# A change to a kernel

A Trainium2 kernel in raw Bass. Each change is traced through the code before it is run; then its result is given, and at the end why.

## The inputs

From the reference program:

~~~python
D_MODEL = 1024
BATCH = 1
SEQ = 1024
DEPTH = 2
DEC_BATCH = 8
DEC_SEQ = 4
PAST_LEN = 1024
PAGE_SIZE = 128
MIX_WIDTH = D_MODEL
M_HEADS = 4
M_DV = (MIX_WIDTH // 2) // M_HEADS
M_DK = M_DV // 2
M_WIDTH = M_HEADS * M_DV
M_CHUNK = 64
GATE_CAP = 15.0
A_HEADS = 4
A_NOPE = 128
A_ROPE = 64
A_DV = (MIX_WIDTH - M_WIDTH) // A_HEADS
A_WIDTH = A_HEADS * A_DV
Q_RANK = 384
KV_RANK = 256
LAT_DIM = KV_RANK + A_ROPE
ROPE_THETA = 10000.0
Q_BLOCK = 128
D_FF = 2816
CONV_W = 3
PLE_DIM = 256
EPS = 1e-6
IN_SIZES = (M_HEADS * M_DK, M_HEADS * M_DK, M_WIDTH, M_WIDTH, M_HEADS, M_HEADS, Q_RANK, KV_RANK, A_ROPE)
kernel_name = 'hymba_mlstm_mla_convffn_step'
~~~

The reference program's inputs, by name, type and shape:

~~~text
x_prompt: float32 [1, 1024, 1024]
x_sample: float32 [8, 4, 1024]
p_prompt: float32 [2, 1, 1024, 256]
p_sample: float32 [2, 8, 4, 256]
cache_mla: float32 [2, 80, 128, 320]
state_mlstm_C: float32 [2, 8, 4, 64, 128]
state_mlstm_n: float32 [2, 8, 4, 64]
state_mlstm_m: float32 [2, 8, 4]
state_ffn_conv: float32 [2, 8, 2, 5632]
page_table: int32 [8, 8]
norm_mix: float32 [2, 1024]
w_in: float32 [2, 1024, 2248]
m_gate_bias: float32 [2, 2, 4]
m_norm: float32 [2, 4, 128]
mla_q_norm: float32 [2, 384]
mla_w_uq: float32 [2, 384, 768]
mla_kv_norm: float32 [2, 256]
mla_w_uk: float32 [2, 256, 4, 128]
mla_w_uv: float32 [2, 256, 4, 128]
w_out: float32 [2, 1024, 1024]
norm_ffn: float32 [2, 1024]
ffn_w_up: float32 [2, 1024, 5632]
ffn_conv: float32 [2, 3, 5632]
ffn_conv_b: float32 [2, 5632]
ffn_w_down: float32 [2, 2816, 1024]
ple_norm: float32 [2, 1024]
ple_w_gate: float32 [2, 1024, 1024]
ple_w_proj: float32 [2, 256, 1024]
final_norm: float32 [1024]
~~~

## The kernel

This version passes the check below. Parts that the changes do not touch are left out, as marked.

~~~python
import contextlib
import math
from contextlib import ExitStack
import numpy as np
import concourse.bass as bass
from concourse import mybir
F32 = mybir.dt.float32
F32R = mybir.dt.float32r
I32 = mybir.dt.int32
ALU = mybir.AluOpType
ACT = mybir.ActivationFunctionType
AXX = mybir.AxisListType.X
P = 128
D_MODEL, SEQ, DEPTH = 1024, 1024, 2
DEC_BATCH, DEC_SEQ, PAGE, N_PAGES = 8, 4, 128, 8
M_HEADS, M_DK, M_DV = 4, 64, 128
A_HEADS, A_NOPE, A_ROPE, A_DV = 4, 128, 64, 128
Q_RANK, KV_RANK = 384, 256
# ... lines 19 to 21 left out
NS = DEC_BATCH * DEC_SEQ
NT = SEQ + NS
NC = 3
CH = NT // NC
TT = SEQ // P + 1
NTP = TT * P
JW = 2048
# ... lines 29 to 33 left out
KW, VW = KV_RANK + RW, KV_RANK
MW = KW + VW
PW = N_PAGES * MW
C_ID, C_PERM, C_ONE, C_ST, C_QK, C_SEL = 0, P, 2 * P, 3 * P, 4 * P, 5 * P
# ... lines 38 to 45 left out
V_CB = V_CW + 2 * FT * CONV_W
# ... lines 47 to 49 left out
M_KR = M_CKV + 2 * NT
M_CATM = M_KR + NT
M_CATA = M_CATM + 4 * NT
M_QR = M_CATA + 4 * NT
# ... lines 54 to 57 left out
M_V = M_CQ + 3 * NT
# ... lines 59 to 62 left out
M_CQH = M_SSQ + 4 * TT + 4
M_UQ = M_CQH + 3 * NT
M_CS = M_UQ + 2 * 768 + 4 * 768
M_SQ = M_CS + 2 * NT
M_KROT = M_SQ + 2304
# ... lines 68 to 74 left out
    def at(self, word, name, shape, dt=F32):
        assert word % 8 == 0 and word + math.prod(shape[1:]) <= SLAB, name
        return self.nc.alloc_sbuf_tensor_at(name, shape, dt, offset=self.base + 4 * word)
# ... lines 78 to 107 left out
    ph = Phase(nc, names)
# ... lines 109 to 111 left out
class Chain:
    def __init__(self, eng, sem, base=0):
        self.eng, self.sem, self.base, self.n = eng, sem, base, 0
    def __call__(self, instruction):
        self.n += 1
        instruction.then_inc(self.sem, 1)
        self.eng.wait_ge(self.sem, self.base + self.n)
RING = dict(stage_loaded=2, hi_made=1, lo_made=1)
class WeightRing:
    def __init__(self, take, ph, name, slots=2, stages=None, width=JW, take_parts=None):
        self.ph = ph
# ... lines 123 to 126 left out
    def load(self, sp, j, src, width, slot=None, half=None, free=None):
# ... lines 128 to 133 left out
    def hi(self, act, j, width, used=None, slot=None, half=None, dst=None):
        slot = j % 2 if slot is None else slot
        half = j // self.stages if half is None else half
        staged = slot % self.stages
        act.wait_ge(self.ph["stage_loaded"][staged], (half + 1) * 16)
        if used is not None:
            act.wait_ge(*used)
        dst = self.parts[:, slot] if dst is None else dst
        act.activation(dst[:, 0, 0:width], self.stage[:, staged, 0:width], ACT.Copy).then_inc(self.ph["hi_made"], 1)
    def lo(self, dve, j, width, slot=None, dst=None):
        slot = j % 2 if slot is None else slot
        dve.wait_ge(self.ph["hi_made"], j + 1)
        dst = self.parts[:, slot] if dst is None else dst
        dve.tensor_tensor(dst[:, 1, 0:width], self.stage[:, slot % self.stages, 0:width], dst[:, 0, 0:width].bitcast(F32),
                          ALU.subtract).then_inc(self.ph["lo_made"], 1)
# ... lines 149 to 155 left out
        self.cos_sin = op["cos_sin"]
# ... lines 157 to 176 left out
        self.lat_out = op["lat_out"]
# ... lines 178 to 181 left out
def ds1(i):
    return bass.ds(i, 1)
def chunk(c):
    return slice(c * CH, (c + 1) * CH)
NORM = dict(sum_made=1, rt_made=1, rb_made=1, spread_done=1, spread_made=1, hf_made=1, nhi_made=1, nlo_made=1)
def token_tile(c):
    at = c * P if c < TT - 1 else NT - P
    return slice(at, at + P)
class Norm:
    def __init__(self, take, ph, core, name, source, scaled_to, gain, out=None):
        self.ph, self.core, self.source, self.scaled_to = ph, core, source, scaled_to
        self.gain, self.out = gain, out
        self.columns = take(f"{name}_norm_columns", [P, 2, TT])
    def sums(self, pe):
        for c in range(TT):
            mm = pe.matmul(self.core.psum[:, 0, c:c + 1], self.core.norm[:, token_tile(c)],
                           self.core.ones[:, 0:1], start=(c == 0), stop=True, skip_group_check=True)
        mm.then_inc(self.ph["sum_made"], 1)
# ... lines 200 to 206 left out
    def spread(self, pe):
        pe.wait_ge(self.ph["rb_made"], 1)
        for c in range(TT):
            tr = pe.transpose(self.core.psum[:, 1 + c // 4, c % 4 * P:(c % 4 + 1) * P],
# ... lines 211 to 213 left out
    def keep(self, act):
        for i in range(3):
            act.wait_ge(self.ph["spread_done"], i + 1)
            src = self.core.psum[:, 1 + i, :] if i < 2 else self.core.psum[:, 3, P - NS:P]
            dst = self.core.norm[:, 512 * i:512 * (i + 1)] if i < 2 else self.core.norm[:, SEQ:NT]
            act.activation(dst, src, ACT.Copy).then_inc(self.ph["spread_made"], 1)
    def scale(self, dve, k):
        dve.scalar_tensor_tensor(self.scaled_to(k), self.source(k), self.gain[:, k:k + 1], self.core.norm[:],
                                 ALU.mult, ALU.mult).then_inc(self.ph["hf_made"], 1)
# ... lines 223 to 230 left out
class Squares:
    def __init__(self, take, ph, core, name):
        self.ph, self.core = ph, core
        self.sq = take(f"{name}_squares", [P, 2, CH])
    def square(self, act, X, g):
# ... lines 236 to 238 left out
        dst = self.core.norm[:, chunk(c)] if t == 0 else self.sq[:, g % 2, :]
        act.activation(dst, X[:, t, chunk(c)], ACT.Square).then_inc(self.ph["sq_made"], 1)
    def add(self, dve, g):
# ... lines 242 to 248 left out
def first_squares(nc, core):
    with ExitStack() as st:
        take = core.slab.bump(0)
        X = take("x_first", [P, KX, NT])
        ph, block = st.enter_context(phase(nc, **SQUARES, x_loaded=KX, x_stored=KX))
        squares = Squares(take, ph, core, "first")
# ... lines 255 to 277 left out
        ph, block = st.enter_context(phase(nc, **NORM, x_loaded=KX, y_stored=KX))
        norm = Norm(take, ph, core, "final_norm", lambda k: X[:, k, :], lambda k: X[:, k, :], gain)
# ... lines 280 to 303 left out
def first_job(pe, ph, ps, W, H, split, groups=2 * NC):
# ... lines 305 to 315 left out
MIX_TILES = [("last", 0), ("og", 0)], [("k", 0)], [("v", 0)], [("v", 1)], [("q", 0), ("q", 1)], \
# ... lines 317 to 326 left out
def mix_projection(nc, core, mem):
    l = core.l
    ckv, kr, cq, qT, kTM, vTM = mem.ckv, mem.kr, mem.cq, mem.qT, mem.kTM, mem.vTM
    rows, cwc, hS, ssq = mem.rows, mem.cwc, mem.hS, mem.ssq
# ... lines 331 to 334 left out
    JOBS = len(MIX_TILES)
    MIXED = START[5]
    B_D, B_A, B_S, B_KT, B_UPD, B_NUM = 3, 4, 5, 7, 7, 3
    with ExitStack() as st:
# ... lines 339 to 346 left out
        def view(at, n, pattern=None, rows_=P, **sizes):
# ... lines 348 to 353 left out
        kT = view(512, 512, "p (b h n) -> p b h n", b=2, h=2)
# ... lines 355 to 361 left out
        ig, lf, b_, m_ = (cq[0:4, i, :] if i < 3 else ckv[0:4, 0, :] for i in range(4))
        reset = ckv[0:4, 1, :]
        ph, block = st.enter_context(phase(
            nc, **RING, **NORM, mm_done=1, bank_free=1, og_stored=2, ones_made=1, x_loaded=XS,
# ... lines 366 to 372 stand in the diff
        ps = core.psum
        def bank(g):
            return g if g < 8 else (g - 8) % NB
# ... lines 376 to 378 left out
        def _(sp):
            def weights(j):
                ring.load(sp, j, core.w_in[ds1(l), j].rearrange("l p n -> (l p) n"), JW)
# ... lines 382 to 385 left out
            def out_gate(n):
                t, c = n // NC, n % NC
                g = next(g for g, (_, _, kind, tile, c_) in enumerate(GROUPS) if (kind, tile, c_) == ("og", t, c))
                sp.wait_ge(ph["bank_free"], g + 1)
                sp.dma_start(core.og_dram[:, t, chunk(c)], og[:, n % 2, :]).then_inc(ph["og_stored"][n % 2], 16)
# ... lines 391 to 395 left out
            sp.dma_start(m0[:], core.m_in[ds1(l)].rearrange("l h b -> (l h) b")).then_inc(ph["gates_loaded"], 16)
# ... lines 397 to 429 left out
        def _(dve):
# ... lines 431 to 502 left out
            def outputs(c):
# ... lines 504 to 513 left out
                for i in range(2):
                    dve.tensor_tensor(vTM[:, c, i::2, 0:M_DV], num[:, i, :, 0:M_DV],
                                      den[:, 1, i::2].unsqueeze(2).to_broadcast([P, 2, M_DV]),
                                      ALU.mult).then_inc(ph["h_made"], 1)
                dve.wait_ge(ph["qa_made"], 3 * (c + 1))
                for h in range(M_HEADS):
                    s = state[part(h), h // 2, :]
                    dve.scalar_tensor_tensor(s, s, last[part(h), c % 2, h:h + 1],
                                             ps[part(h), B_UPD, (h // 2) * DV1:(h // 2 + 1) * DV1],
                                             ALU.mult, ALU.add).then_inc(ph["state_made"], 1)
# ... lines 524 to 533 left out
            ring.lo(dve, 1, JW)
            gates_first()
            ring.lo(dve, 2, JW)
            gates_rest()
            core.gate_steps = gate_step.n
            ring.lo(dve, 3, JW)
            ring.lo(dve, 4, JW)
            gate_columns()
# ... lines 542 to 550 stand in the diff
        @block.scalar
        def _(act):
            n_og = 0
            def evacuate(g):
# ... lines 555 to 557 left out
                src = ps[:, bank(g), 0:CH]
                if kind == "last":
                    act.activation(gates[:, 0, chunk(c)], src[64:68], ACT.Copy)
                    act.activation(gates[:, 1, chunk(c)], src[96:100], ACT.Copy)
                    act.activation(kr[64:128, chunk(c)], src[0:64], ACT.Copy)
                    act.activation(kr[0:64, chunk(c)], src[0:64], ACT.Copy).then_inc(ph["bank_free"], 1)
                elif kind in TOKEN_MAJOR:
                    to, fro = (slice(0, P), slice(0, P)) if c < TT - 1 else (slice(0, NS), slice(P - NS, P))
                    src = ps[fro, bank(g), 0:256]
                    if kind == "k":
                        act.activation(kTM[to, c, :], src, ACT.Copy, scale=M_DK ** -0.5)\
                           .then_inc(ph["bank_free"], 1)
                    else:
                        act.activation(vTM[to, c, 2 * t:2 * t + 2, 0:M_DV],
                                       src.rearrange("p (h n) -> p h n", h=2), ACT.Copy)\
                           .then_inc(ph["bank_free"], 1)
                elif kind == "og":
                    if n_og >= 2:
                        act.wait_ge(ph["og_stored"][n_og % 2], 16 * (n_og // 2))
                    act.activation(og[:, n_og % 2, :], src, ACT.Copy).then_inc(ph["bank_free"], 1)
                    n_og += 1
                else:
                    dst = (qT if kind == "q" else cq if kind == "cq" else ckv)[:, t, chunk(c)]
                    act.activation(dst, src, ACT.Copy).then_inc(ph["bank_free"], 1)
# ... lines 582 to 585 left out
            def gate_logs():
# ... lines 587 to 589 left out
                act.activation(gates[:, 1, :], gates[:, 1, :], ACT.Exp, scale=-GATE_CAP).then_inc(ph["gate_act"], 1)
# ... lines 591 to 593 left out
            def gate_exps():
# ... lines 595 to 598 left out
                act.activation(cwr[64:68, 0:NT], m_, ACT.Exp, scale=-1.0).then_inc(ph["gate_act"], 1)
            def decays(c):
# ... lines 601 to 603 left out
                act.activation(kT[:, c % 2], ps[:, B_KT, 0:256].rearrange("p (h n) -> p h n", h=2),
                               ACT.Copy).then_inc(ph["kT_made"], 1)
                act.wait_ge(ph["dm_made"], c + 1)
                for h in range(M_HEADS):
                    ac = act.activation(dm[:, c % 2, h, :], dm[:, c % 2, h, :], ACT.Exp,
                                        bias=cwc[:, c, h:h + 1])
                ac.then_inc(ph["decay_made"], 1)
            def squares(c):
                act.wait_ge(ph["h_made"], 2 * (c + 1))
                for h in range(M_HEADS):
                    if c or h:
# ... lines 615 to 620 stand in the diff
            for k in range(KX):
                norm.high(act, k)
                if k == 4:
                    ring.hi(act, 1, JW)
# ... lines 625 to 629 left out
                    gate_exps()
            act.wait_ge(ph["state_zeroed"], 2)
            act.wait_ge(ph["cwc_made"], 2)
# ... lines 633 to 638 stand in the diff
        @block.tensor
        def _(pe):
            def dense(g):
                j, i, kind, t, c = GROUPS[g]
                if g in START:
                    pe.wait_ge(ph["lo_made"], j + 1)
                if g >= 8:
                    pe.wait_ge(ph["bank_free"], evacuated_before(g))
                W = ring.parts[:, j % 2]
# ... lines 648 to 658 left out
            def gate_columns():
                pe.wait_ge(ph["gate_act"], 6)
                pe.wait_ge(ph["bank_free"], 8)
                for c in range(TT):
                    tr = pe.transpose(ps[:, B_D + c // 5, (c % 5) * 96:(c % 5) * 96 + 96],
                                      cwr[:, c * P:(c + 1) * P], core.ident[0:96, 0:96])
                    if c in (4, 8):
                        tr.then_inc(ph["gate_tr"], 1)
            def spread(c):
# ... lines 668 to 678 left out
                for hp in range(2):
                    tr = pe.transpose(ps[:, B_KT, hp * P:(hp + 1) * P], kTM[:, c, hp * P:(hp + 1) * P],
# ... lines 681 to 712 left out
            pe.wait_ge(ph["lo_made"], 1)
# ... lines 714 to 728 left out
def mla_prepare(nc, core, mem):
    l = core.l
    at = core.slab.at
    C = SEQ // P
    ckv, kr, cq, qT, kTM, vTM = mem.ckv, mem.kr, mem.cq, mem.qT, mem.kTM, mem.vTM
    rows, cwc, hS, ssq = mem.rows, mem.cwc, mem.hS, mem.ssq
    catm, qn, qr, kn, vt = mem.cat, mem.qn, mem.qr, mem.kn, mem.vt
    latp = at(M_CATA, "lat_parts", [P, 2, 2, NT], F32R)
    cqh = at(M_CQH, "cq_high", [P, 3, NT], F32R)
    cql = at(M_CQ, "cq_low", [P, 3, NT], F32R)
    qrot = at(M_CQH, "q_rotated", [P, 2, NT])
    krot = at(M_KROT, "k_rotated", [P, NT])
# ... lines 741 to 749 stand in the diff
    kw = take("ks_weighted", [NS, 256])
    kT = take("ks_T", [P, 2, NS])
    dm = take("ds_in", [NS, 4, NS])
# ... lines 753 to 758 left out
    kwb = at(M_SQ, "ks_by_sequence", [NS, DEC_BATCH, 256])
    ukv = at(M_SQ, "ukv_stage", [P, JW])
    ukvp = at(M_V, "ukv_parts", [P, 2, JW], F32R)
# ... lines 762 to 769 stand in the diff
    ps = core.psum
# ... lines 771 to 777 stand in the diff
            state_made=1, sq_step=1, state_stored=1))
        ring = WeightRing(core.slab.bump(M_UQ), ph, "mla_queries", width=W)
        tok = slice(SEQ, NT)
        tiles = [(cq[:, i, :], V_QN + i, 0, cqh[:, i, :], cql[:, i, :]) for i in range(3)] + \
                [(ckv[:, i, :], V_KVN + i, 1, latp[:, 0, i, :], latp[:, 1, i, :]) for i in range(2)]
        def heads_of(c):
            return vTM[:, c, :, 0:M_DV] if c < C else hS[:]
        @block.sync
# ... lines 786 to 839 stand in the diff
        def _(pe):
            def spread():
                for i, base in ((0, 0), (1, 32)):
                    for h in range(M_HEADS):
                        pe.matmul(ps[:, B_A if i else B_ROW, h * NS:(h + 1) * NS],
# ... lines 845 to 855 stand in the diff
                for h in range(M_HEADS):
                    mm = pe.matmul(ps[0:NS, B_S + h % 2, (h // 2) * NS:(h // 2 + 1) * NS], kT[part(h), h // 2, :],
                                   qT[part(h), h // 2, tok], start=True, stop=True)
# ... lines 859 to 865 stand in the diff
                for c in range(TT):
                    out = ps[:, RB[i] + c // 4, c % 4 * P:(c % 4 + 1) * P] if c < TT - 1 else \
                        ps[:, TAIL[i][0], TAIL[i][1]:TAIL[i][1] + P]
                    tr = pe.transpose(out, rt[:, 1, i, c:c + 1].to_broadcast([P, P]), core.ident)
                tr.then_inc(ph["rb_done"], 1)
            def numerator(h):
                if h == 0:
                    pe.wait_ge(ph["c0_loaded"], 16)
                    pe.wait_ge(ph["step"], 9)
                out = ps[0:NS, B_S + h % 2, NUM_ + (h // 2) * DV1:NUM_ + (h // 2 + 1) * DV1]
                pe.matmul(out, sd[:, h, :], vTM[0:NS, C, h, :], start=True, stop=False)
                for b in range(DEC_BATCH):
                    mm = pe.matmul(out, qab[part(h), h // 2, b, :], c0[part(h), b, h // 2, :],
                                   start=False, stop=(b == DEC_BATCH - 1))
                if h == M_HEADS - 1:
                    mm.then_inc(ph["num_done"], 1)
            def update(b):
# ... lines 883 to 885 left out
                if b >= 2:
                    pe.wait_ge(ph["state_made"], M_HEADS * (b - 1))
# ... lines 888 to 905 left out
            def expand(e):
                n = UQ + e
                bank_wait(n)
                for k in range(2):
# ... lines 910 to 914 left out
                    else:
                        t = e - KN
                        w = [ukvp[:, i, 1024 + k * 512:1024 + (k + 1) * 512] for i in range(2)]
# ... lines 918 to 920 left out
            def heads_turned(c):
                pe.wait_ge(ph["hn_made"], c + 1)
                if c < 2:
                    pe.wait_ge(ph["scaled"], 5)
                else:
                    pe.wait_ge(ph["cat_made"], c - 1)
# ... lines 927 to 947 stand in the diff
            for k in range(3):
                pe.wait_ge(ph["alo_made"], k + 1)
                for n in range(NC):
                    queries(n, k)
            for n in range(UQ):
                if n >= NC:
                    if n % 6 == 0:
                        pe.wait_ge(ph["lo_made"], n // 6 + 1)
                    bank_wait(n)
                    for k in range(3):
                        queries(n, k)
                if 3 <= n < 3 + TT:
# ... lines 960 to 980 stand in the diff
                g = core.vec[:, gain:gain + 1]
                halves = src[:, 0:SEQ].rearrange("p (b n) -> p b n", b=2)
                dve.scalar_tensor_tensor(halves, halves, g, ps[:, RB[which]:RB[which] + 2, :], ALU.mult, ALU.mult)
                dve.scalar_tensor_tensor(src[:, SEQ:NT], src[:, SEQ:NT], g,
                                         ps[:, TAIL[which][0], TAIL[which][1] + P - NS:TAIL[which][1] + P],
                                         ALU.mult, ALU.mult)\
                   .then_inc(ph["scaled"], 1)
            def low(i):
                src, _, _, hi, lo = tiles[i]
                dve.wait_ge(ph["ahi_made"], i + 1)
                dve.tensor_tensor(lo, src, hi.bitcast(F32), ALU.subtract).then_inc(ph["alo_made"], 1)
            def state(b):
                dve.wait_ge(ph["upd_done"], b + 1)
                for h in range(M_HEADS):
                    s = c0[part(h), b, h // 2, :]
                    dve.scalar_tensor_tensor(s, s, last[part(h), h, b:b + 1],
                                             ps[part(h), B_S + b % 2, NUM_ + (h // 2) * DV1:NUM_ + (h // 2 + 1) * DV1],
                                             ALU.mult, ALU.add).then_inc(ph["state_made"], 1)
            def gated(c):
                n = P if c < C else NS
                dve.wait_ge(ph["otr_done"], c + 1)
                if c == 0:
                    dve.wait_ge(ph["og_made"], M_HEADS)
                for h in range(M_HEADS):
                    col = slice(c * P, c * P + n)
                    op = dve.scalar_tensor_tensor(catm[:, h, col], ps[:, B_OUT + c % 2, h * P:h * P + n],
# ... lines 1007 to 1020 stand in the diff
            a = ps[:, B_A, 0:4 * NS].rearrange("p (h n) -> p h n", h=4)
            for i in range(2):
                step(dve.tensor_tensor(qa[part(i)], a[part(i), i::2, :], qT[part(i), :, tok], ALU.mult))
            step(dve.tensor_copy(last[:], a[:, :, DEC_SEQ - 1::DEC_SEQ]))
            own = core.const[:, C_OWN:C_OWN + DEC_BATCH * NS].rearrange("p (b t) -> p b t", b=DEC_BATCH)
# ... lines 1026 to 1048 stand in the diff
            low(1)
            low(2)
            dve.wait_ge(ph["num_done"], 1)
            num = ps[0:NS, B_S:B_S + 2, NUM_:NUM_ + 2 * DV1].rearrange("p b (h n) -> p b h n", h=2)
            em = cwc[0:NS, C, 64:68].rearrange("p (h b) -> p b h", b=2)
            d = den[:, 0, :].rearrange("p (h b) -> p b h", b=2)
            step(dve.scalar_tensor_tensor(d, num[:, :, :, M_DV], -1.0, em, ALU.mult, ALU.max))
            step(dve.tensor_tensor(d, num[:, :, :, M_DV], d, ALU.max))
            step(dve.reciprocal(den[:, 1, :], den[:, 0, :]))
# ... lines 1058 to 1067 left out
            for c in range(C):
# ... lines 1069 to 1071 left out
                if c == 3:
                    ring.lo(dve, 2, W)
                if c == 4:
                    dve.wait_ge(ph["hrt_made"], 2)
                    dve.reciprocal(hrt[:, 1, 4 * C:4 * TT], hrt[:, 0, 4 * C:4 * TT]).then_inc(ph["hrs_made"], 1)
            gated(C)
# ... lines 1078 to 1085 stand in the diff
                if t == 0:
                    dve.wait_ge(ph["state_stored"], 16)
                dve.tensor_copy(vt[:, t, :], ps[:, n % NB, :]).then_inc(ph["vt_made"], 1)
        @block.scalar
        def _(act):
            def evacuate(n):
                act.wait_ge(ph["mm_done"], n + 1)
                if n < UQ:
                    t, c = n // NC, n % NC
                    dst = qr[:, t, chunk(c)] if t < 2 else qn[:, t - 2, chunk(c)]
                    act.activation(dst, ps[:, n % NB, 0:CH], ACT.Copy).then_inc(ph["bank_free"], 1)
                else:
                    e = n - UQ
                    act.activation(kn[:, e // 2, e % 2 * 512:(e % 2 + 1) * 512], ps[:, n % NB, :], ACT.Copy)\
                       .then_inc(ph["bank_free"], 1)
            def high(i):
# ... lines 1102 to 1129 stand in the diff
                    if n == 0:
                        act.wait_ge(ph["og_loaded"], 16)
                    act.activation(og[:, n, :], og[:, n, :], ACT.Sigmoid).then_inc(ph["og_made"], 1)
                if n == 5:
                    ring.hi(act, 2, W, (ph["mm_done"], 6))
                    act.wait_ge(ph["step"], 14)
                    for h in range(M_HEADS):
                        if h:
                            act.wait_ge(ph["sq_step"], h)
                        act.activation(junk[:], hS[0:NS, h, :], ACT.Square,
                                       accum_out=ssq[0:NS, 4 * C + h:4 * C + h + 1]).then_inc(ph["sq_step"], 1)
# ... lines 1141 to 1149 stand in the diff
def load_pages(sp, core, b, dst, loaded, keys=True, values=True):
    ids = [sp.value_load(core.page_ids[0:1, b * N_PAGES + j:b * N_PAGES + j + 1], min_val=0,
                         max_val=core.n_pool - 1) for j in range(N_PAGES)]
    lo, hi = 0 if keys else KW, MW if values else KW
    for j, page in enumerate(ids):
        src = core.cache[ds1(core.l), ds1(page), :, lo:hi].rearrange("l g p n -> (l g p) n")
        sp.dma_start(dst[:, j * MW + lo:j * MW + hi], src).then_inc(loaded, 16)
def mla_prompt(nc, core, kr, qn, qr, kn, vt, cat, pages):
    with ExitStack() as st:
# ... lines 1159 to 1162 left out
        ph, block = st.enter_context(phase(
            nc, s_done=1, masked=1, max_step=1, neg_made=1,
            exp_done=1, rec_step=1, p_made=1, tr_done=1, pt_made=1, o_done=1, o_used=1, pages_loaded=1))
        ps = core.psum
# ... lines 1167 to 1176 left out
        def _(pe):
# ... lines 1178 to 1199 left out
            for n in range(len(blocks)):
# ... lines 1201 to 1205 left out
                for m, (_, j0, j1) in enumerate(groups[n]):
# ... lines 1207 to 1209 left out
                    for j in range(j0, j1):
                        tr = pe.transpose(ps[:, 4 + q % 2, (j - j0) * P:(j - j0 + 1) * P],
# ... lines 1212 to 1272 left out
def mla_sample(nc, core, ckv, kr, qn, qr, cat, pages):
    l = core.l
    RQ = 32
    with ExitStack() as st:
# ... lines 1277 to 1293 left out
        ph, block = st.enter_context(phase(
            nc, w_loaded=1, pages_loaded=5, latents_loaded=3, zeroed=1, ql_done=1, q_made=1,
            new_done=1, new_made=1, s_done=1, stepd=1, exp_done=1, tr_done=1, pt_made=1, o_done=1,
            o_made=1, oT_done=1, oT_made=1, ha_done=1, ha_made=1))
        ps = core.psum
# ... lines 1299 to 1315 left out
        def _(pe):
# ... lines 1317 to 1322 left out
            for r in range(2):
                tr = pe.transpose(ps[:, 6, r * P:(r + 1) * P], ckv[:, r, NT - P:NT], core.ident)
            tr.then_inc(ph["new_done"], 1)
            pe.wait_ge(ph["q_made"], 16)
            for gr in range(2):
                SB = 3 * gr
# ... lines 1329 to 1342 left out
                for k in range(3):
                    for q in range(4):
                        src = ckv[:, k, SEQ:NT] if k < 2 else kr[:, SEQ:NT]
# ... lines 1346 to 1354 left out
                for j in range(N_PAGES):
                    tr = pe.transpose(ps[:, 6 + j // 4, (j % 4) * P:(j % 4 + 1) * P],
# ... lines 1357 to 1372 left out
                for r in range(2):
                    tr = pe.transpose(ps[:, SB + 2, r * P:(r + 1) * P], o[:, r * P:(r + 1) * P], core.ident)
# ... lines 1375 to 1383 left out
        def _(act):
# ... lines 1385 to 1398 left out
            for gr in range(2):
                SB = 3 * gr
# ... lines 1401 to 1420 left out
        def _(dve):
            step = Chain(dve, ph["stepd"])
            for gr in range(2):
                SB = 3 * gr
# ... lines 1425 to 1444 left out
        ph, block = st.enter_context(phase(nc, **RING, **SQUARES, x_loaded=1, chi_made=1, clo_made=1, mm_done=1,
                                           x_made=1))
        take = core.slab.bump(M_QR, X_AT)
        catp = Halves(*(take(f"heads_{part_}", [P, KX, NT], F32R) for part_ in ("high", "low")))
        squares = Squares(take, ph, core, "out_projection")
        ring = WeightRing(take, ph, "out_projection")
        ps = core.psum
# ... lines 1452 to 1525 left out
        ph, block = st.enter_context(phase(
            nc, **RING, **NORM, **SQUARES, hist_loaded=1, zeroed=1, mm_done=1, u_free=1, x_made=1, conv_step=1,
            tail_made=1, silu_made=1, g_made=1, ghi_made=1, glo_made=1, tail_stored=1))
        ring = WeightRing(sb, ph, "conv_ffn")
        squares = Squares(sb, ph, core, "conv_ffn")
        norm = Norm(sb, ph, core, "conv_ffn", lambda k: X[:, k, :], lambda k: t[:, k % 2, :],
                    core.vec[:, V_FFN:V_FFN + KX], H)
        ps = core.psum
# ... lines 1534 to 1747 left out
def layer_embedding(nc, core, X):
    l = core.l
    with ExitStack() as st:
# ... lines 1751 to 1756 left out
        ph, block = st.enter_context(phase(nc, **RING, **NORM, **SQUARES, p_loaded=1, phi_made=1, plo_made=1,
                                           mm_done=1, sg_made=1, prod_made=1, x_made=1, x_stored=1))
        ring = WeightRing(sb, ph, "layer_embedding")
        squares = Squares(sb, ph, core, "layer_embedding")
        norm = Norm(sb, ph, core, "layer_embedding", lambda k: X[:, k, :], lambda k: pf[:, k % 2, :],
                    core.vec[:, V_PLE:V_PLE + KX], H)
        ps = core.psum
# ... lines 1764 to 1833 left out
        def _(pe):
# ... lines 1835 to 1845 left out
            pe.wait_ge(ph["lo_made"], 1)
            for g in range(4):
                projection(g)
            pe.wait_ge(ph["lo_made"], 2)
            first_job(pe, ph, ps, ring.parts[:, 1], H, ph["nlo_made"], groups=4)
            for g in range(4, KX * NC):
                j, t, c = g // 6 + 1, g // NC, g % NC
                if g % 6 == 0:
                    pe.wait_ge(ph["lo_made"], j + 1)
# ... lines 1855 to 1862 left out
def load_phase(nc, pairs):
    with phase(nc, copied=1) as (ph, block):
        @block.sync
        def _(sp):
            for dst, src in pairs:
                sp.dma_start(dst, src).then_inc(ph["copied"], 16)
            sp.wait_ge(ph["copied"], 16 * len(pairs))
class MixTensors:
    def __init__(self, slab):
        at = slab.at
        self.ckv = at(M_CKV, "ckv", [P, 2, NT])
# ... lines 1874 to 1879 stand in the diff
        self.kn = at(M_KN, "a_k", [P, A_HEADS, SEQ])
        self.vt = at(M_VT, "a_v", [P, SEQ // P, A_HEADS * A_DV])
        self.cq = at(M_CQ, "cq", [P, 3, NT])
        self.vTM = at(M_V, "m_v", [P, TT, M_HEADS, DV1])
        self.rows = at(M_ROWS, "m_rows", [64, NT])
        self.cwc = at(M_CWC, "m_columns", [P, TT, 96])
        self.hS = at(M_HS, "m_h_sample", [P, M_HEADS, M_DV])
        self.ssq = at(M_SSQ, "m_ssq", [P, 4 * TT])
def build_program(nc, operands, n_pool):
    core = Core(operands)
    core.n_pool = n_pool
    core.x_dram = nc.dram_tensor("x_residual", (P, KX, NT), F32).ap()
    core.og_dram = nc.dram_tensor("out_gate", (P, 4, NT), F32).ap()
    with ExitStack() as whole:
        def keep(stack, name, shape, dt=F32):
            return stack.enter_context(nc.sbuf_tensor(name, shape, dt))
        core.psum = whole.enter_context(nc.psum_tensor("psum", [P, 8, 512], F32))
        core.const = keep(whole, "constants", [P, C_N])
        core.vec = keep(whole, "vectors", [P, V_N])
        core.norm = keep(whole, "norm", [P, NT])
        final = keep(whole, "final_gain", [P, KX])
        core.page_ids = keep(whole, "page_ids", [1, DEC_BATCH * N_PAGES], I32)
        core.slab = Slab(nc, whole)
        core.ident = core.const[:, C_ID:C_ID + P]
        core.ones = core.const[:, C_ONE:C_ONE + P]
        core.one_col = core.const[:, C_ONE:C_ONE + 1]
        core.eps = core.const[:, C_EPS:C_EPS + 1]
# ... lines 1907 to 1909 left out
        with nc.Fori(0, DEPTH) as l:
            core.l = l
            load_phase(nc, [(core.vec[:], core.vec_in[ds1(l)].rearrange("l p n -> (l p) n"))])
            mem = MixTensors(core.slab)
# ... lines 1914 to 1956 left out
def tiles(w, width):
    L, K, N = w.shape
# ... lines 1959 to 1965 left out
def kernel(**inputs):
# ... lines 1967 to 1969 left out
    L = DEPTH
    const, cos_sin, reset = shape_constants()
# ... lines 1972 to 1992 left out
    for at, name in ((V_MIX, "norm_mix"), (V_FFN, "norm_ffn"), (V_PLE, "ple_norm"), (V_QN, "mla_q_norm"),
                     (V_KVN, "mla_kv_norm")):
# ... lines 1995 to 2004 left out
    C = w["state_mlstm_C"].reshape(L, DEC_BATCH, 2, 2, M_DK, M_DV)
# ... lines 2006 to 2060 left out
~~~

## The check

Each version is built for the chip and then run in the instruction-level simulator with its race detector on. The run must end, and the outputs must be finite and agree with the reference within bounds. A version can fail by a data race, a semaphore race, a deadlock, NaN or inf, wrong values, a read of memory that it has not written, or a refusal by the build. The simulator fills memory that was never written with NaN and refuses most reads of bytes that still belong to an earlier tile.

## Change 1, to the kernel above

~~~diff
--- before.py
+++ after.py
@@ -366,7 +366,7 @@
             gates_loaded=1, gate_act=1, gate_dve=1, gate_tr=1, gate_zeroed=1, m_ready=1, m_stored=1, cwc_made=1,
             state_zeroed=1, bcast_done=1, kT_done=1, s_done=1, num_done=1, upd_done=1, kT_made=1,
             dm_made=1, decay_made=1, qa_made=1, sd_made=1, kw_made=1, den_step=1, h_made=1,
-            state_made=1, sq_step=1, state_stored=1))
+            state_made=1, sq_step=1, state_stored=1, lsq_made=1, lsq_added=1))
         norm = Norm(sb, ph, core, "mix_projection", lambda k: xs[:, k % XS, :],
                     lambda k: xs[:, k % XS, :], core.vec[:, V_MIX:V_MIX + KX], H)
         ring = WeightRing(slab.bump(M_QR, M_QK), ph, "mix_projection", stages=1, take_parts=slab.bump(M_KN, M_CQ))
@@ -542,9 +542,17 @@
             ring.lo(dve, 5, JW)
             ring.lo(dve, 6, JW)
             dve.wait_ge(ph["cwc_made"], 2)
+            def latent_squares(c):
+                total = (core.norm, core.norm, mem.sqk)[c - 4]
+                dve.wait_ge(ph["lsq_made"], (2, 3, 5)[c - 4])
+                if c == 5:
+                    dve.wait_ge(ph["lsq_added"], 1)
+                dve.tensor_tensor(total[:], total[:], mem.sqt[:], ALU.add).then_inc(ph["lsq_added"], 1)
             for c in range(NCK):
                 decays(c)
                 decayed_scores(c)
+                if 4 <= c < 7:
+                    latent_squares(c)
                 outputs(c)
                 if c in (1, 3):
                     ring.lo(dve, 7 + c // 2, JW)
@@ -615,6 +623,18 @@
                         act.wait_ge(ph["sq_step"], M_HEADS * c + h)
                     act.activation(junk, vTM[:, c, h, 0:M_DV], ACT.Square,
                                    accum_out=ssq[:, 4 * c + h:4 * c + h + 1]).then_inc(ph["sq_step"], 1)
+            def latent_squares(c):
+                if c == 4:
+                    act.wait_ge(ph["lo_made"], JOBS)
+                    pairs = (core.norm, cq[:, 0, :]), (mem.sqt, cq[:, 1, :])
+                elif c == 5:
+                    act.wait_ge(ph["lsq_added"], 1)
+                    pairs = (mem.sqt, cq[:, 2, :]),
+                else:
+                    act.wait_ge(ph["lsq_added"], 2)
+                    pairs = (mem.sqk, ckv[:, 0, :]), (mem.sqt, ckv[:, 1, :])
+                for dst, latent in pairs:
+                    act.activation(dst[:], latent, ACT.Square).then_inc(ph["lsq_made"], 1)
             norm.root(act)
             norm.keep(act)
             ring.hi(act, 0, JW)
@@ -633,6 +653,8 @@
             for c in range(NCK):
                 evacuate(MIXED + 3 * c)
                 decays(c)
+                if 4 <= c < 7:
+                    latent_squares(c)
                 evacuate(MIXED + 3 * c + 1)
                 evacuate(MIXED + 3 * c + 2)
                 squares(c)
@@ -741,9 +763,6 @@
     cs = at(M_CS, "rope_cos_sin", [P, 2, NT])
     hrt = at(M_KROT + NT, "h_rms", [P, 2, 4 * TT])
     rt = at(M_KROT + NT + 72, "mla_rt", [P, 2, 2, TT])
-    sqa, sqb = (at(M_SQ + NT * i, f"squares_q{i}", [P, NT]) for i in range(2))
-    sqc, sk0, sk1 = (at(M_CATM + NT * i, name, [P, NT]) for i, name in enumerate(("squares_q2", "squares_k0",
-                                                                                  "squares_k1")))
     og = at(M_KN, "og_all", [P, 4, NT])
     take = core.slab.bump(M_KN + 4 * NT)
     c0 = take("state_sample", [P, DEC_BATCH, 2, DV1])
@@ -762,8 +781,9 @@
     W = 3 * 256
     UQ, KN, VT = 18, 8, 8
     NB = 3
-    B_ROW, B_S, B_SUM, B_OUT = 3, 4, 6, 6
-    B_A, KT_ = 7, 8 * NS
+    B_ROW, B_S, B_SUM, B_OUT = 3, 4, (6, 4), 6
+    B_A, B_KT = 7, 5
+    TURN = 12
     NUM_ = P
     RB = (0, 6)
     TAIL = (2, 0), (B_ROW, 3 * P)
@@ -771,7 +791,7 @@
     with ExitStack() as st:
         ph, block = st.enter_context(phase(
             nc, **RING, cs_loaded=1, og_loaded=1, c0_loaded=1, ukv_loaded=1, ukv_hi=1, ukv_lo=1,
-            sq_made=1, sqq_step=1, sqk_step=1, sums_done=1, rt_made=1, rs_made=1, rb_done=1, scaled=1,
+            sums_done=1, rt_made=1, rs_made=1, rb_done=1, scaled=1,
             ahi_made=1, alo_made=1, mm_done=1, bank_free=1, vt_made=1, rot_done=1, rope_step=1, roped=1,
             lat_stored=1, hrt_made=1, hrs_made=1, hn_made=1, otr_done=1, og_made=1, cat_made=1,
             kT_done=1, kT_made=1, s_done=1, step=1, decay_made=1, num_done=1, kwb_made=1, upd_done=1,
@@ -786,54 +806,40 @@
         def _(sp):
             def uq(j):
                 ring.load(sp, j, core.w_uq[ds1(l), j].rearrange("l p n -> (l p) n"), W)
-            sp.dma_start(cs[:], core.cos_sin).then_inc(ph["cs_loaded"], 16)
             uq(0)
             sp.dma_start(c0[:], core.state_in[ds1(l)].rearrange("l p b h n -> (l p) b h n"))\
               .then_inc(ph["c0_loaded"], 16)
             uq(1)
+            sp.dma_start(cs[:], core.cos_sin).then_inc(ph["cs_loaded"], 16)
             sp.dma_start(og[:], core.og_dram).then_inc(ph["og_loaded"], 16)
             uq(2)
             sp.wait_ge(ph["scaled"], 5)
             sp.dma_start(core.lat_out[ds1(l), :, 0:2, :].rearrange("l p k n -> (l p) k n"), ckv[:])\
-              .then_inc(ph["lat_stored"], 16)
-            sp.wait_ge(ph["roped"], 2)
-            sp.dma_start(core.lat_out[ds1(l), 0:64, 2, :].rearrange("l p n -> (l p) n"), kr[0:64, :])\
               .then_inc(ph["lat_stored"], 16)
             sp.wait_ge(ph["upd_done"], DEC_BATCH)
             sp.dma_start(ukv[:], core.w_ukv[ds1(l)].rearrange("l p n -> (l p) n")).then_inc(ph["ukv_loaded"], 16)
             sp.wait_ge(ph["state_made"], DEC_BATCH * M_HEADS)
             sp.dma_start(core.state_s_out[ds1(l)].rearrange("l p b h n -> (l p) b h n"), c0[:])\
               .then_inc(ph["state_stored"], 16)
+            sp.wait_ge(ph["roped"], 2)
+            sp.dma_start(core.lat_out[ds1(l), 0:64, 2, :].rearrange("l p n -> (l p) n"), kr[0:64, :])\
+              .then_inc(ph["lat_stored"], 16)
             sp.wait_ge(ph["lat_stored"], 32)
             sp.wait_ge(ph["state_stored"], 16)
         @block.gpsimd
         def _(pool):
-            sqq_step = Chain(pool, ph["sqq_step"])
-            pool.wait_ge(ph["sq_made"], 2)
-            sqq_step(pool.tensor_tensor(sqa[:], sqa[:], sqb[:], ALU.add))
-            pool.wait_ge(ph["sq_made"], 3)
-            sqq_step(pool.tensor_tensor(sqa[:], sqa[:], sqc[:], ALU.add))
             def roped(src, rotated, rotations, n):
                 pool.wait_ge(ph["rot_done"], rotations)
                 pool.tensor_tensor(src, src, cs[:, 0, :], ALU.mult).then_inc(ph["roped"], 1)
                 pool.wait_ge(ph["roped"], n)
                 pool.wait_ge(ph["rope_step"], rotations)
                 pool.tensor_tensor(src, src, rotated, ALU.add).then_inc(ph["roped"], 1)
-            def normed(c):
-                pool.wait_ge(ph["hrs_made"], 1 if c < C else 2)
-                pool.tensor_tensor(heads_of(c), heads_of(c),
-                                   hrt[:, 1, 4 * c:4 * c + 4].unsqueeze(2).to_broadcast([P, 4, P]),
-                                   ALU.mult).then_inc(ph["hn_made"], 1)
             pool.wait_ge(ph["step"], 1)
-            pool.wait_ge(ph["sums_done"], 2)
             for b in range(DEC_BATCH):
                 pool.tensor_scalar(kwb[:, b, :], kw[:], core.const[0:NS, C_BM + b:C_BM + b + 1],
                                    1.0, ALU.mult, ALU.mult).then_inc(ph["kwb_made"], 1)
-            for c in range(C):
-                normed(c)
             pool.wait_ge(ph["cs_loaded"], 16)
             roped(kr[:], krot[:], NC, 1)
-            normed(C)
             for t in range(2):
                 roped(qr[:, t, :], qrot[:, t, :], NC * (t + 2), 2 * t + 3)
         @block.tensor
@@ -845,11 +851,16 @@
                                   core.const[base:base + 4, C_SEL + h * P:C_SEL + (h + 1) * P],
                                   rows[base:base + 4, tok], start=True, stop=True)
                 for hp in range(2):
-                    tr = pe.transpose(ps[:, B_SUM, KT_ + hp * NS:KT_ + (hp + 1) * NS],
+                    tr = pe.transpose(ps[:, B_KT, hp * NS:(hp + 1) * NS],
                                       kTM[0:NS, C, hp * P:(hp + 1) * P], core.ident[0:NS, 0:NS])
                 tr.then_inc(ph["kT_done"], 1)
-            def rotated(src, bank, c):
-                pe.matmul(ps[:, bank, 0:CH], core.const[:, C_PERM:C_PERM + P], src[:, chunk(c)],
+            def rotated(i):
+                src = (kr, qr[:, 0, :], qr[:, 1, :])[i // NC]
+                if i >= NC:
+                    pe.wait_ge(ph["bank_free"], i + 1 - NC)
+                if i >= 2:
+                    pe.wait_ge(ph["rope_step"], i - 1)
+                pe.matmul(ps[:, B_ROW + i % 2, 0:CH], core.const[:, C_PERM:C_PERM + P], src[:, chunk(i % NC)],
                           start=True, stop=True).then_inc(ph["rot_done"], 1)
             def scores():
                 pe.wait_ge(ph["kT_made"], 1)
@@ -859,7 +870,7 @@
                 mm.then_inc(ph["s_done"], 1)
             def sums(i, squares):
                 for c in range(TT):
-                    mm = pe.matmul(ps[:, B_SUM, 16 * i + c:16 * i + c + 1], squares[:, token_tile(c)],
+                    mm = pe.matmul(ps[:, B_SUM[i], c:c + 1], squares[:, token_tile(c)],
                                    core.ones[:, 0:1], start=(c == 0), stop=True, skip_group_check=True)
                 mm.then_inc(ph["sums_done"], 1)
             def inverse_rows(i):
@@ -927,21 +938,16 @@
                 for h in range(M_HEADS):
                     tr = pe.transpose(ps[:, B_OUT + c % 2, h * P:(h + 1) * P], heads_of(c)[:, h, :], core.ident)
                 tr.then_inc(ph["otr_done"], 1)
+            sums(0, core.norm)
+            sums(1, mem.sqk)
             spread()
-            for c in range(NC):
-                rotated(kr, c, c)
             scores()
-            pe.wait_ge(ph["sqk_step"], 3)
-            sums(1, sk0)
-            pe.wait_ge(ph["sqq_step"], 2)
-            sums(0, sqa)
-            numerator(0)
             pe.wait_ge(ph["rs_made"], 1)
-            pe.wait_ge(ph["rope_step"], NC)
+            inverse_rows(0)
+            pe.wait_ge(ph["rs_made"], 2)
             pe.wait_ge(ph["step"], 5)
-            for i in range(2):
-                inverse_rows(i)
-            for h in range(1, M_HEADS):
+            inverse_rows(1)
+            for h in range(M_HEADS):
                 numerator(h)
             pe.wait_ge(ph["lo_made"], 1)
             pe.wait_ge(ph["scaled"], 3)
@@ -960,21 +966,20 @@
                     heads_turned(n - 3)
                 if n < DEC_BATCH:
                     update(n)
+                if n >= TURN:
+                    if n == TURN:
+                        pe.wait_ge(ph["scaled"], 5)
+                        pe.wait_ge(ph["state_made"], DEC_BATCH * M_HEADS)
+                    rotated(n - TURN)
             pe.wait_ge(ph["ukv_lo"], 1)
             pe.wait_ge(ph["alo_made"], 5)
             for e in range(KN + VT):
                 expand(e)
-                if e < 2 * NC:
-                    if e == 0:
-                        pe.wait_ge(ph["bank_free"], 2 * NC)
-                        pe.wait_ge(ph["state_made"], DEC_BATCH * M_HEADS)
-                    if e >= 2:
-                        pe.wait_ge(ph["rope_step"], NC + e - 1)
-                    rotated(qr[:, e // NC, :], B_ROW + e % 2, e % NC)
+                if e < NC:
+                    rotated(2 * NC + e)
         @block.vector
         def _(dve):
             step = Chain(dve, ph["step"])
-            sqk_step = Chain(dve, ph["sqk_step"])
             def scale(i):
                 src, gain, which, _, _ = tiles[i]
                 dve.wait_ge(ph["rb_done"], 1 + which)
@@ -1007,14 +1012,19 @@
                                                   core.vec[:, V_MN + h:V_MN + h + 1], og[:, h, col],
                                                   ALU.mult, ALU.mult)
                 op.then_inc(ph["cat_made"], 1)
-            def turned(n, bank, dst, c):
-                dve.wait_ge(ph["rot_done"], n + 1)
-                dve.tensor_tensor(dst[:, chunk(c)], ps[:, bank, 0:CH], cs[:, 1, chunk(c)], ALU.mult)\
+            def turned(i):
+                dst, c = (krot, qrot[:, 0, :], qrot[:, 1, :])[i // NC], i % NC
+                dve.wait_ge(ph["rot_done"], i + 1)
+                dve.tensor_tensor(dst[:, chunk(c)], ps[:, B_ROW + i % 2, 0:CH], cs[:, 1, chunk(c)], ALU.mult)\
                    .then_inc(ph["rope_step"], 1)
             step(dve.tensor_tensor(kw[:].rearrange("p (h n) -> p h n", h=4),
                                    kTM[0:NS, C, :].rearrange("p (h n) -> p h n", h=4),
                                    cwc[0:NS, C, 32:36].unsqueeze(2).to_broadcast([NS, 4, 64]), ALU.mult))
-            sqk_step(dve.tensor_tensor(sk0[:], ckv[:, 0, :], ckv[:, 0, :], ALU.mult))
+            dve.wait_ge(ph["hrt_made"], 1)
+            dve.reciprocal(hrt[:, 1, 0:4 * C], hrt[:, 0, 0:4 * C]).then_inc(ph["hrs_made"], 1)
+            for i in range(2):
+                dve.wait_ge(ph["rt_made"], i + 1)
+                dve.reciprocal(rt[:, 1, i], rt[:, 0, i]).then_inc(ph["rs_made"], 1)
             dve.wait_ge(ph["kT_done"], 1)
             mask = core.const[0:NS, C_MS:C_MS + NS].unsqueeze(1).to_broadcast([NS, 4, NS])
             step(dve.tensor_tensor(dm[:], ps[0:NS, B_ROW, 0:4 * NS].rearrange("p (h n) -> p h n", h=4), mask, ALU.add))
@@ -1026,23 +1036,14 @@
             for hp in range(2):
                 step(dve.tensor_tensor(qab[:, hp], qa[:, hp, :].unsqueeze(1).to_broadcast([P, DEC_BATCH, NS]),
                                        own, ALU.mult))
-            sqk_step(dve.tensor_tensor(sk1[:], ckv[:, 1, :], ckv[:, 1, :], ALU.mult))
-            sqk_step(dve.tensor_tensor(sk0[:], sk0[:], sk1[:], ALU.add))
+            ring.lo(dve, 0, W)
+            scale(0)
             dve.wait_ge(ph["s_done"], 1)
             dve.wait_ge(ph["decay_made"], 1)
             for i in range(2):
                 step(dve.tensor_tensor(sd[:, i::2, :],
                                        ps[0:NS, B_S + i, 0:2 * NS].rearrange("p (h n) -> p h n", h=2),
                                        dm[:, i::2, :], ALU.mult))
-            dve.wait_ge(ph["cs_loaded"], 16)
-            for c in range(NC):
-                turned(c, c, krot, c)
-            dve.wait_ge(ph["hrt_made"], 1)
-            dve.reciprocal(hrt[:, 1, 0:4 * C], hrt[:, 0, 0:4 * C]).then_inc(ph["hrs_made"], 1)
-            dve.wait_ge(ph["rt_made"], 2)
-            dve.reciprocal(rt[:, 1], rt[:, 0]).then_inc(ph["rs_made"], 1)
-            scale(0)
-            ring.lo(dve, 0, W)
             scale(1)
             low(0)
             scale(2)
@@ -1078,8 +1079,9 @@
             dve.wait_ge(ph["ukv_hi"], 1)
             dve.tensor_tensor(ukvp[:, 1, :], ukv[:], ukvp[:, 0, :].bitcast(F32), ALU.subtract)\
                .then_inc(ph["ukv_lo"], 1)
-            for n in range(2 * NC):
-                turned(NC + n, B_ROW + n % 2, qrot[:, n // NC, :], n % NC)
+            dve.wait_ge(ph["cs_loaded"], 16)
+            for i in range(3 * NC):
+                turned(i)
             for t in range(VT):
                 n = UQ + KN + t
                 dve.wait_ge(ph["mm_done"], n + 1)
@@ -1102,28 +1104,33 @@
                 src, _, _, hi, _ = tiles[i]
                 act.wait_ge(ph["scaled"], i + 1)
                 act.activation(hi, src, ACT.Copy).then_inc(ph["ahi_made"], 1)
-            for i, dst in enumerate((sqa, sqb)):
-                act.activation(dst[:], cq[:, i, :], ACT.Square).then_inc(ph["sq_made"], 1)
+            def normed(c):
+                act.wait_ge(ph["hrs_made"], 1 if c < C else 2)
+                for h in range(M_HEADS):
+                    ac = act.activation(heads_of(c)[:, h, :], heads_of(c)[:, h, :], ACT.Copy,
+                                        scale=hrt[:, 1, 4 * c + h:4 * c + h + 1])
+                ac.then_inc(ph["hn_made"], 1)
+            act.activation(hrt[:, 0, 0:4 * C], ssq[:, 0:4 * C], ACT.Sqrt, bias=core.eps, scale=1.0 / M_DV)\
+               .then_inc(ph["hrt_made"], 1)
+            for i, d in enumerate((Q_RANK, KV_RANK)):
+                act.wait_ge(ph["sums_done"], i + 1)
+                act.activation(rt[:, 0, i, :], ps[:, B_SUM[i], 0:TT], ACT.Sqrt, bias=core.eps,
+                               scale=1.0 / d).then_inc(ph["rt_made"], 1)
             act.wait_ge(ph["kT_done"], 1)
-            act.activation(kT[:], ps[:, B_SUM, KT_:KT_ + 2 * NS].rearrange("p (h n) -> p h n", h=2),
+            act.activation(kT[:], ps[:, B_KT, 0:2 * NS].rearrange("p (h n) -> p h n", h=2),
                            ACT.Copy).then_inc(ph["kT_made"], 1)
-            act.activation(sqc[:], cq[:, 2, :], ACT.Square).then_inc(ph["sq_made"], 1)
+            ring.hi(act, 0, W)
             act.wait_ge(ph["step"], 2)
             for h in range(M_HEADS):
                 ac = act.activation(dm[:, h, :], dm[:, h, :], ACT.Exp, bias=cwc[0:NS, C, h:h + 1])
             ac.then_inc(ph["decay_made"], 1)
-            act.activation(hrt[:, 0, 0:4 * C], ssq[:, 0:4 * C], ACT.Sqrt, bias=core.eps, scale=1.0 / M_DV)\
-               .then_inc(ph["hrt_made"], 1)
-            act.wait_ge(ph["sums_done"], 2)
-            for i, d in enumerate((Q_RANK, KV_RANK)):
-                act.activation(rt[:, 0, i, :], ps[:, B_SUM, 16 * i:16 * i + TT], ACT.Sqrt, bias=core.eps,
-                               scale=1.0 / d).then_inc(ph["rt_made"], 1)
-            ring.hi(act, 0, W)
             for i in range(3):
                 high(i)
             ring.hi(act, 1, W)
             for n in range(UQ):
                 evacuate(n)
+                if n < C:
+                    normed(n)
                 if n in (2, 3):
                     high(n + 1)
                 if n < M_HEADS:
@@ -1141,9 +1148,12 @@
                     act.wait_ge(ph["sq_step"], M_HEADS)
                     act.activation(hrt[:, 0, 4 * C:4 * TT], ssq[:, 4 * C:4 * TT], ACT.Sqrt, bias=core.eps,
                                    scale=1.0 / M_DV).then_inc(ph["hrt_made"], 1)
-            act.wait_ge(ph["ukv_loaded"], 16)
-            act.wait_ge(ph["otr_done"], C)
-            act.activation(ukvp[:, 0, :], ukv[:], ACT.Copy).then_inc(ph["ukv_hi"], 1)
+                if n == C:
+                    normed(C)
+                if n == TURN:
+                    act.wait_ge(ph["ukv_loaded"], 16)
+                    act.wait_ge(ph["otr_done"], C)
+                    act.activation(ukvp[:, 0, :], ukv[:], ACT.Copy).then_inc(ph["ukv_hi"], 1)
             act.wait_ge(ph["cat_made"], TT)
             for e in range(KN):
                 evacuate(UQ + e)
@@ -1874,6 +1884,8 @@
         self.kr = at(M_KR, "k_rope", [P, NT])
         self.cat = at(M_CATM, "heads_out", [P, KX, NT])
         self.qr = at(M_QR, "a_q_rope", [P, 2, NT])
+        self.sqk = at(M_QR, "kv_squares", [P, NT])
+        self.sqt = at(M_QR + NT, "one_square", [P, NT])
         self.qT = at(M_QK, "m_q", [P, 2, NT])
         self.kTM = at(M_QK + 2 * NT, "m_k", [P, TT, 256])
         self.qn = at(M_QK, "a_q_nope", [P, A_HEADS, NT])
~~~

### Trace

1. Inventory, in diff order.
- Mix phase: semaphores `lsq_made` and `lsq_added`. The vector and scalar engines each gain `latent_squares(c)` at c = 4, 5, 6, on `core.norm`, `mem.sqk`, `mem.sqt`, `cq`, `ckv`.
- MLA prepare: five square buffers go. `B_SUM` becomes banks (6, 4), `B_KT` bank 5, `TURN` 12. `sq_made`, `sqq_step`, `sqk_step` go.
- Sync: the `cs` load moves later, and the store of `kr` goes behind the state store.
- GpSimd: loses the square sums, `normed`, and the wait on `sums_done`.
- PE: sums come first, `inverse_rows` splits, and `rotated(i)` runs at n = 12 to 17 and e = 0 to 2.
- Vector: reciprocals and `scale(0)` move earlier; nine `turned(i)` run at the end.
- Scalar: gains `normed`, and the `ukv` copy moves to n = 12.
- `MixTensors`: `sqk` at `M_QR`, `sqt` at `M_QR + NT`.

2. Counts of the squares. At c=4 scalar writes `core.norm` = cq0² and `sqt` = cq1², so `lsq_made` = 2. Vector waits 2, adds, and `lsq_added` = 1. At c=5 scalar waits 1 and writes cq2² (3); vector waits 3 and 1, adds (2). At c=6 scalar waits 2 and writes `sqk` and `sqt` (5); vector waits 5 and adds. Each overwrite of `sqt` follows the add that read it, and each semaphore has one incrementing engine.

3. Does `sqk`/`sqt` hit the weight stage? `slab.bump(M_QR, M_QK)` spans 2·1056 = 2112 words, and one stage takes 2048, so both buffers lie on it. The guard is `act.wait_ge(ph["lo_made"], JOBS)`. The vector's last `ring.lo` is `7 + c // 2` = 8 at c=3, the ninth; the lo is the last reader of the stage. JOBS is nine if the unseen tail of `MIX_TILES` agrees with those calls.

4. Can that wait deadlock? `ring.hi(8)` is not printed. In the earlier version the vector passes `lo(8)` before its `decays(4)`, and scalar `decays(4)` waits `dm_made` 5, which comes after that. So hi(8) must already stand before scalar finishes `decays(4)`, hence before the new `latent_squares(4)`. No cycle.

5. Are `cq` and `ckv` complete? Groups MIXED to MIXED+23 are eight tiles of three chunks. At c=4 the first four tiles are evacuated, at c=5 five, at c=6 six. The order of tiles is in left-out lines; cq0 and cq1 must be among the first four, cq2 in five, both ckv in six. The same-engine read after write: `squares(c-1)` waits on `sq_step` of its own later activations, issued after the tiles' evacuations, and scalar is strict FIFO. Whether `view(...)` rests on `core.norm` is also unseen; the printed `kT` view takes 512 words at 512 and `dm` needs 1024 more, so it does not look like a 1056-word row.

6. PE start in MLA prepare. Sums go to bank 6 and bank 4, columns 0 to 8. `spread` writes 7, 3 and 5. `scores` writes banks 4 and 5 after `kT_made`. Scalar reads bank 6, then 4, then 5, and only then raises `kT_made`, so both old readers are finished. The first sum has `start=True`; the other columns find clear bits and overwrite, as the Trainium skill's PSUM page states for matmuls without `first_mm`.

7. `inverse_rows(0)` uses banks 0 to 2 after `rs_made` 1. `inverse_rows(1)` uses 6, 7 and 3: the sum in 6 was read before `rs_made` 2, and steps kw 1, dm 2, qa 3 and 4, last 5 show that 3 and 7 were read. Numerators wait step 9 = qab 6 and 7, sd 8 and 9, so banks 4 and 5 are read first. While vector reads 0 to 2 in `scale`, PE works in 3 to 7. Queries into banks 0 to 2 keep the wait `scaled` 3.

8. Deadlock there? Scalar needs only `sums_done`, `kT_done` and the stage before hi(0). Vector needs `hrt_made`, `rt_made`, `kT_done`, then hi(0) and `rb_done` 1; PE gives `rb_done` 1 without any step. `decay_made` needs step 2. The chain runs forward.

9. `normed` on scalar. Each `ACT.Copy` has a [P,1] scale, which ACTIVATE takes as a per-partition operand. PE at n=3 waits `hn_made` 1, made after evacuate(0); at n=11 it waits 9, made after evacuate(8). `normed(8)` waits `hrs_made` 2. The vector makes that at c=4; `gated(4)` needs only `heads_turned(4)` at PE n=7, and `hrt_made` 2 comes from scalar n=5. evacuate(8) already implies PE passed n=7. No cycle. The squares of `hS` are read before, by `sq_step` 4.

10. `ukvp` overwrites `vTM` at `M_V`. The copy waits `otr_done` 8, so head chunks 0 to 7 are read; slot 8 begins at word 4128, beyond 4096. `ukv_loaded` depends on `upd_done` 8 and `scaled` 5, both before PE n=12.

11. Rotations. i=0 (n=12) follows `scaled` 5 (bank 3 tail read) and `state_made` 32 (bank 4 read). i=2 (n=14) waits `rope_step` 1; vector gets there after `ukv_hi`, made at scalar n=12 from PE's mm 13. i=3 waits `bank_free` 1, i=8 waits 6: the evacuated qr chunks i−3. i=6 to 8 fall at e=0 to 2. Total nine, matching `3 * NC`; GpSimd's 3, 6, 9 fit.

12. Suspicion: `qrot` shares `M_CQH` with `cqh`, and queries still read `cqh` at n=16 and 17. `turned(3)` writes chunk 0 of row 0 after rotated(3), issued behind queries(15), the last user of chunk 0. i=4 and i=5 follow queries 16 and 17 for chunks 1 and 2 likewise. Row 1 is written later still. MATMULs complete in program order, so `rot_done` covers them. The body of `queries` is left out; its destination `chunk(c)` fits a chunked moving operand.

13. Removed waits. `sums_done` on GpSimd guarded `kwb` against `sqa` at `M_SQ`; those buffers are gone. `qr` overwrites `sqk` only at evacuate(0), after mm_done, behind the sums on PE. `cs` is waited for by GpSimd and vector. `state_stored` is issued before sync waits on `roped`, so `vt` at t=0 cannot hang on it. `lat_stored` is tested only at its total, 32.

14. Weighing. No printed line gives a fault. The riskiest access is the vector's write of `qrot` over `cqh` while queries remain; `rot_done` in `turned(i)`, chunk by chunk, closes it. Residual risk lies in the unseen tile order and views of the mix phase. The forecast is that the version passes.

Verdict before the run: it passes the check (chance of passing: 79 in 100).

### Result

The version passed the check. It also gave the right result on a Trainium2 chip.

## Why change 1 passed

A near version failed with a data race:

~~~text
PsumBankConflict: PSUM bank conflict (core 0): Activation READ(psum) and the earlier PE WRITE(psum) both use PSUM bank 6, partitions 0-31, and nothing orders them: the earlier instruction is PE instruction #1765 and engine Activation is only synchronized with PE instructions through #1756.
Prior Instruction I-3220 :  PE Matmult out=[dt.float32@psum_set+3096:[[4096, 128], [1, 1]]] in=[dt.float32@constants_set+256:[[1513, 128], [1, 1]], dt.float32@kv_squares_315_set+928:[[1056, 128], [1, 128]]] start_tensor_calc=False stop_tensor_calc=True tile_size=(128, 128) tile_position=(0, 0)  update:S[sums_done_0]++1
[cut]
~~~

From that version to this one:

~~~diff
--- before.py
+++ after.py
@@ -782,5 +782,5 @@
     UQ, KN, VT = 18, 8, 8
     NB = 3
-    B_ROW, B_S, B_SUM, B_OUT = 3, 4, 6, 6
+    B_ROW, B_S, B_SUM, B_OUT = 3, 4, (6, 4), 6
     B_A, B_KT = 7, 5
     TURN = 12
@@ -817,7 +817,4 @@
             sp.dma_start(core.lat_out[ds1(l), :, 0:2, :].rearrange("l p k n -> (l p) k n"), ckv[:])\
               .then_inc(ph["lat_stored"], 16)
-            sp.wait_ge(ph["roped"], 2)
-            sp.dma_start(core.lat_out[ds1(l), 0:64, 2, :].rearrange("l p n -> (l p) n"), kr[0:64, :])\
-              .then_inc(ph["lat_stored"], 16)
             sp.wait_ge(ph["upd_done"], DEC_BATCH)
             sp.dma_start(ukv[:], core.w_ukv[ds1(l)].rearrange("l p n -> (l p) n")).then_inc(ph["ukv_loaded"], 16)
@@ -825,4 +822,7 @@
             sp.dma_start(core.state_s_out[ds1(l)].rearrange("l p b h n -> (l p) b h n"), c0[:])\
               .then_inc(ph["state_stored"], 16)
+            sp.wait_ge(ph["roped"], 2)
+            sp.dma_start(core.lat_out[ds1(l), 0:64, 2, :].rearrange("l p n -> (l p) n"), kr[0:64, :])\
+              .then_inc(ph["lat_stored"], 16)
             sp.wait_ge(ph["lat_stored"], 32)
             sp.wait_ge(ph["state_stored"], 16)
@@ -871,5 +871,5 @@
             def sums(i, squares):
                 for c in range(TT):
-                    mm = pe.matmul(ps[:, B_SUM, 16 * i + c:16 * i + c + 1], squares[:, token_tile(c)],
+                    mm = pe.matmul(ps[:, B_SUM[i], c:c + 1], squares[:, token_tile(c)],
                                    core.ones[:, 0:1], start=(c == 0), stop=True, skip_group_check=True)
                 mm.then_inc(ph["sums_done"], 1)
@@ -1115,5 +1115,5 @@
             for i, d in enumerate((Q_RANK, KV_RANK)):
                 act.wait_ge(ph["sums_done"], i + 1)
-                act.activation(rt[:, 0, i, :], ps[:, B_SUM, 16 * i:16 * i + TT], ACT.Sqrt, bias=core.eps,
+                act.activation(rt[:, 0, i, :], ps[:, B_SUM[i], 0:TT], ACT.Sqrt, bias=core.eps,
                                scale=1.0 / d).then_inc(ph["rt_made"], 1)
             act.wait_ge(ph["kT_done"], 1)
~~~

The easiest place to break is the start of MLA prepare, where PE makes two sums back to back. Scalar takes the first at `act.wait_ge(ph["sums_done"], i + 1)` with i = 0, which the last matmul of `sums(0, core.norm)` meets while `sums(1, mem.sqk)` may still be writing. `B_ROW, B_S, B_SUM, B_OUT = 3, 4, (6, 4), 6` keeps that right: the read is in bank 6, the running writes are in bank 4.

The near version had `B_SUM` = 6 for both, 16 columns apart. Its message names a write at 3096 = 6·512 + 16 + 8, the last column of the second sum, reading `kv_squares` and raising `sums_done`. Activation was ordered only through #1756, nine instructions before #1765, one sum of `TT` = 9 matmuls. So the read is likely the first square root.

The deciding rule is in the message and in the Trainium skill's PSUM page: two engines may not touch one bank and quadrant unordered, disjoint columns included. By that page the near version could collide on a chip (not run). The diff also moves the wait on `roped` 2 behind the `ukv` load. In the near order that load waits for `roped`, which needs `turned(i)`, which waits for `ukv_hi` and so for that load; this is a separate hang by the code, which the message does not report.

Bank 4 is reused by `scores()` only after `kT_made`, which scalar raises after both reads.

The trace in hindsight. Step 6 comes nearest: it puts the sums in banks 6 and 4 and orders the later reuse of bank 4. It does not ask whether PE's second sum runs during scalar's first read, the danger the near version shows; step 14 names `qrot` over `cqh` instead. That access is closed too, by `rot_done` after the last query of each chunk.



Steps 3, 5, 10 and 12 lean on left-out lines: the tail of `MIX_TILES`, the tile order and views, `DV1`, the body of `queries`. The pass shows no fault there in the runs made.

To carry over. When a wait on two PSUM results is split so that the first is read while PE still makes the second, check that the two lie in different banks (or quadrants), since different columns of one bank do not separate the engines.
